# A change to a kernel

A Trainium2 kernel in raw Bass. Each change is traced through the code before it is run; then its result is given, and at the end why.

## The inputs

From the reference program:

~~~python
D_MODEL = 1024
BATCH = 1
SEQ = 512
DEPTH = 1
EPS = 1e-6
D_MIX = D_MODEL
GLA_HEADS = 4
GLA_DK = 64
GLA_DV = 128
GLA_WIDTH = GLA_HEADS * GLA_DV
GLA_QK_WIDTH = GLA_HEADS * GLA_DK
GLA_GATE_RANK = 16
GLA_GATE_NORMALIZER = 16.0
GLA_CHUNK = 64
SSD_HEADS = 8
SSD_HEAD_DIM = 64
SSD_WIDTH = SSD_HEADS * SSD_HEAD_DIM
SSD_GROUPS = 2
SSD_STATE = 64
SSD_CONV = 4
SSD_CHUNK = 128
SSD_BC_WIDTH = SSD_GROUPS * SSD_STATE
SSD_CONV_DIM = SSD_WIDTH + 2 * SSD_BC_WIDTH
IN_SIZES = (GLA_QK_WIDTH, GLA_QK_WIDTH, GLA_WIDTH, GLA_GATE_RANK, GLA_WIDTH,
            SSD_WIDTH, SSD_CONV_DIM, SSD_HEADS)
IN_TOTAL = (2 * GLA_QK_WIDTH + 2 * GLA_WIDTH + GLA_GATE_RANK
            + SSD_WIDTH + SSD_CONV_DIM + SSD_HEADS)
PEER_HEADS = 8
PEER_KEYS = 128
PEER_EXPERTS = PEER_KEYS * PEER_KEYS
PEER_TOPK = 16
PEER_DQ = 256
PEER_HALF = PEER_DQ // 2
PEER_BLOCK = 128
DEPTH_2 = 2
CHUNK = 64
N_A_LAYERS = DEPTH_2 // 2
N_B_LAYERS = DEPTH_2 - N_A_LAYERS
GMLP_BLOCK = 128
LN_EPS = 1e-5
def setup_inputs(seed=0):
    out = dict(first_inputs(seed))
    for name, value in second_inputs(seed + 1).items():
        if name != "x":
            out[name + "_2"] = value
    return out
def setup_inputs(seed=0):
    import zlib
    import numpy as np
    out = dict(_drawn_inputs(seed))
    spreads = {}
    factors = {'gla_norm_w': 3.313,
     'a_ln_b_2': 6.16,
     'ssd_conv_b': 3.333,
     'ssd_norm_w': 4.134,
     'norm_ffn_w': 3.382}
    for name, (base, spread) in spreads.items():
        noise = np.random.default_rng([zlib.crc32(name.encode()), seed]).standard_normal(out[name].shape)
        drawn = base * np.exp(spread * noise) if base else spread * noise
        out[name] = jnp.asarray(drawn.astype(out[name].dtype))
    for name, factor in factors.items():
        out[name] = (out[name] * factor).astype(out[name].dtype)
    return out
~~~

## The kernel

This version passes the check below. Parts that the changes do not touch are left out, as marked.

~~~python
import numpy as np
import concourse.bass as bass
from concourse import mybir
from contextlib import ExitStack
F32 = mybir.dt.float32
F32R = mybir.dt.float32r
I32 = mybir.dt.int32
U32 = mybir.dt.uint32
BF16 = mybir.dt.bfloat16
F16 = mybir.dt.float16
ALU = mybir.AluOpType
ACT = mybir.ActivationFunctionType
AX = mybir.AxisListType
T = 512
SP = 128
ND = T - SP
BW = 64
NB = ND // BW
NR = ND - 2 * BW
NL = 6
V_ORDER = list(range(128 - NL, 128)) + list(range(128 - NL))
EPS = 1e-6
LN_EPS = 1e-5
NEG = -3.0e38
GSCALE = 32768.0
COLS = {}
_n = 0
for _name, _k in (("mix", 8), ("ffn", 8), ("fin", 8), ("g2", 64), ("kv", 8), ("glab", 2), ("glan", 1),
                  ("cw", 24), ("cb", 6), ("dskip", 4), ("ssdn", 4), ("dtb", 1), ("alog", 1)):
    COLS[_name] = _n
    _n += _k
NVEC = _n
IN_A, IN_V, IN_Z, IN_G, W_OUT, W_Q, W_U, W_V = 0, 11, 15, 19, 23, 31, 47, 175
A_V, A_U, A_O, F0, W_K, W_V2, W_Q2, W_O2, F1, NT = 303, 311, 319, 327, 391, 399, 407, 415, 423, 487
LIN = (0, 1, 2, 3, 4)
XS = {"in": "DDDDDDDD", "out": "DDDDDDDD", "q": 16 * "D", "av": "DDDDDDDD", "ao": "DPPDPDPD", "up0": 16 * "D",
      "k": 16 * "D", "q2": "DDDDDDDD", "o2": "PPPPPPDD", "up1": 16 * "D"}
SUMS = (("in", 8), ("s0", 2), ("s1", 2), ("q", 8), ("fin", 8), ("av", 8),
        ("mo", 8), ("up0", 8), ("f0", 8), ("k", 8), ("o2", 8), ("up1", 8), ("f1", 8))
KEPT = ("in", "av", "up0", "k", "up1")
HALVED = ("q", "mo", "f0", "o2", "f1")
HALF = (slice(0, 256), slice(256, 512))
FIRST_SUMMED = ("q", "mo", "f0", "o2", "f1")
FIRST_ALL = ("q", "mo", "f0", "o2", "f1")
ALL_SUMMED = ("in", "s0", "s1", "fin", "av", "up0", "k", "up1")
class Counts:
    def __init__(self, i, n, sq, add, sb, rs, kept, spr, hf):
        self.i, self.n, self.sq, self.add, self.sb, self.rs, self.kept, self.spr = i, n, sq, add, sb, rs, kept, spr
        self.hf = hf
def sum_counts():
    out, i, sq, add, sb, rs, kept, spr, hf = {}, 0, 0, 0, 0, 0, 0, 0, 0
    for name, n in SUMS:
        two = name in HALVED
        out[name] = Counts(i, n, sq, add, sb, 2 if name in KEPT else rs % 2, kept, spr, hf)
        i, sq, add, sb, hf = i + 1 + two, sq + n + 2 * two, add + max(0, n - 2 - two + (name in FIRST_SUMMED + ALL_SUMMED) + (name in FIRST_ALL)), sb + n - 1, hf + 2 * two
        spr += 1 + two
        rs, kept = rs + (name not in KEPT), kept + (name in KEPT)
    return out
def build_program(nc, A, out):
    ctx = ExitStack()
    def sb(name, shape, dt=F32, scope=None):
        return (scope or ctx).enter_context(nc.sbuf_tensor(name, shape, dt))
    def sem(name):
        return ctx.enter_context(nc.semaphore(name))
    N = sum_counts()
    gA = nc.dram_tensor("gA_scratch", (128, 128, ND), F32, kind="Internal").ap()
    acD = nc.dram_tensor("ac_scratch", (8, T), F32, kind="Internal").ap()
    gG = nc.dram_tensor("gG_scratch", (NB - 2, 128, 128, BW), F32, kind="Internal").ap()
    hT = sb("hT", [128, 8, T])
    operand = ExitStack()
    Xh = sb("Xh", [128, 8, T], F32R, scope=operand)
    Xl = sb("Xl", [128, 8, T], F32R, scope=operand)
    operand.close()
    rows_ = ExitStack()
    vgt = sb("vg", [128, 4, 1024], scope=rows_)
    vat = sb("va", [128, 8, 512], scope=rows_)
    rows_.close()
    under = sb("under", [128, 2, 8, T])
    wraw = sb("wraw", [128, 4, 1024])
    wh = sb("wh", [128, 4, 1024], F32R)
    wl = sb("wl", [128, 4, 1024], F32R)
    tmpb = sb("tmpb", [128, 4, T])
    sqb = sb("sqb", [128, 2, T])
    sqdg = sb("sqdg", [128, 2, T])
    sqacc, dg = sqdg[:, 0, :], sqdg[:, 1, :]
    rsb = sb("rsb", [128, 3, T])
    rst4 = sb("rst4", [128, 3, 4])
    fing = sb("fing", [128, 8])
    ident = sb("ident", [128, 128])
    ones = sb("ones", [128, 128])
    iota = sb("iota", [128, 128])
    vec = sb("vec", [128, NVEC])
    warmb = sb("warmb", [128, 1])
    epsc = sb("epsc", [128, 1])
    leps = sb("leps", [128, 1])
    ps = [ctx.enter_context(nc.psum_tensor(f"ps{i}", [128, T], F32)) for i in range(8)]
    RS, RS4 = rsb[:, 2, :], rst4[:, 2, :]
    mixer = ExitStack()
    xs = sb("xs", [128, 6, T], scope=mixer)
    zs = sb("zs", [128, 4, T], scope=mixer)
    acT_ = sb("acT", [8, T], scope=mixer)
    ea1 = sb("ea1", [8, 1], scope=mixer)
    tri = sb("tri", [128, 128], scope=mixer)
    gmask = sb("gmask", [128, 128], I32, scope=mixer)
    qT = sb("qT", [128, 2, T], scope=mixer)
    kT = sb("kT", [128, 2, T], scope=mixer)
    GE = sb("GE", [128, 4, T], scope=mixer)
    eGl = sb("eGl", [128, 2, 8], scope=mixer)
    kendt = sb("kendt", [128, 4, 256], scope=mixer)
    gss = sb("gss", [128, 4, 4], scope=mixer)
    Xd = sb("Xd", [128, 4, T], scope=mixer)
    Ss = sb("Ss", [128, 4, 256], scope=mixer)
    scm = sb("scm", [128, 2, T], scope=mixer)
    ead = sb("ead", [128, 4, 4], scope=mixer)
    dtt = sb("dtt", [128, 4, 8], scope=mixer)
    act_ = sb("actok", [128, 4, 8], scope=mixer)
    dte = sb("dte", [128, 4, 8], scope=mixer)
    vt = sb("vt", [128, 4, T], scope=mixer)
    Sg = sb("Sg", [128, 2, 8, 128], scope=mixer)
    gs = sb("gs", [128, 4, T], scope=mixer)
    Xw, Bt = vt[:, 0:3, :], vt[:, 3, 0:384].rearrange("p (c n) -> p c n", n=128)
    LT = Sg[:, :, :, :].rearrange("p a c v -> p (a c v)").rearrange("p (h t) -> p h t", t=T)
    ce = gs
    misc = kendt[:, 0:2, :].rearrange("p a t -> p (a t)")
    gsq = kendt[:, :, :].rearrange("p a t -> p (a t)").rearrange("p (b t) -> p b t", t=T)
    gmf = kendt[:, 3, 0:128]
    w2 = dg[:, 0:256]
    mixer.close()
# ... lines 129 to 183 left out
    fo = sb("fo", [128, 8, T], scope=ff)
# ... lines 185 to 212 left out
    s_half = sem("s_half")
# ... lines 214 to 251 left out
    freed = {}
    def bank_free(pe, b):
        if b in freed:
            pe.wait_ge(*freed[b])
# ... lines 256 to 269 left out
    B_AU, B_AO = lin_banks(8), lin_banks(10)
    B_FU = {0: lin_banks(5) + [6, 5] + lin_banks(25), 1: None}
    B_FD = {0: lin_banks(18), 1: None}
    B_K = lin_banks(5) + [6, 5] + lin_banks(1)
    B_Q2 = [3] + [7] * 7
    B_O2 = [7, 2, 3, 0, 1, 4, 3, 0, 1, 2]
    B_FU[1], B_FD[1] = lin_banks(5) + [6, 5] + lin_banks(25), lin_banks(18)
    B_TOK = [[6, 7, 0, 1], [2, 3, 4, 5]]
    B_V2 = [[b for b in range(4) if b != B_K[7]] + [b for b in range(4) if b == B_K[7]], [7, 4, 5, 6]]
    def pe_linear(pe, tile0, ms, banks, x, done, xh=None, xl=None, kcs=8, t0=0, each=None, first=(),
                  beside=None, late=None, soon=False):
        xh, xl = xh or Xh, xl or Xl
        per = kcs // 8
        i = 0
        while i < len(ms):
            group = list(first) if i == 0 and first else [ms[i]]
            for g in group:
                bank_free(pe, banks[g])
            halves = i == 0 and per == 1 and x is not None and len(x) == 16
            if halves:
                first_halves(pe, tile0, group, banks, x, beside, late, soon)
            for q in range(0 if halves else per):
                for g in group:
                    pe.wait_ge(s_wl, tile0 + per * g + q + 1)
                for k in range(8):
                    kc = 8 * q + k
                    if i == 0 and x is not None:
                        pe.wait_ge(*x[kc])
                    for g in group:
                        s = (tile0 + per * g + q) % 4
                        cs = slice(k * 128, k * 128 + 128)
                        mm = three(pe, ps[banks[g]][:, t0:T], wh[:, s, cs], wl[:, s, cs], xh[:, kc, t0:T],
                                   xl[:, kc, t0:T], kc == 0, kc == kcs - 1)
                        if k == 7:
                            mm.then_inc(s_wuse, 1)
                    if each is not None:
                        each(group[-1], kc)
            if halves and late is not None:
                group.append(late)
            for g in group:
                freed[banks[g]] = done(g)
            i += len(group)
    SOON = ({3: (0, 1, 2)}, {1: (5,), 3: (6,), 5: (7,)})
    def first_halves(pe, tile0, group, banks, x, beside, late, soon):
        def chunk(g, hf, kc):
            ts, w, cs = HALF[hf], (tile0 + g) % 4, slice(kc * 128, kc * 128 + 128)
            if hf == 0 and kc == 0:
                pe.wait_ge(s_wl, tile0 + g + 1)
            mm = three(pe, ps[banks[g]][:, ts], wh[:, w, cs], wl[:, w, cs], Xh[:, kc, ts], Xl[:, kc, ts], kc == 0, kc == 7)
            if hf and kc == 7:
                mm.then_inc(s_wuse, 1)
        for hf in range(2):
            if hf and late is not None:
                if not soon:
                    bank_free(pe, banks[late])
                for k in (3, 4) if soon else (0, 1):
                    chunk(late, 0, k)
            for kc in range(8):
                pe.wait_ge(*x[8 * hf + kc])
                for g in group:
                    chunk(g, hf, kc)
                if hf == 0 and beside and kc in beside:
                    beside[kc](pe)
                if soon:
                    if (hf, kc) == (0, 3):
                        bank_free(pe, banks[late])
                    for k in SOON[hf].get(kc, ()):
                        chunk(late, 0, k)
                elif hf and late is not None and kc < 6:
                    chunk(late, 0, kc + 2)
# ... lines 340 to 352 stand in the diff
                    if hf == 0 and kc % 8 == 0:
# ... lines 354 to 368 stand in the diff
            s = n % 4
            pe.wait_ge(s_wl, n + 1)
            for k in range(2):
                kc = 2 * q + k
                if half == 0:
                    pe.wait_ge(*x[kc])
                for tc in range(4):
                    ts = slice(tc * 128, tc * 128 + 128)
                    ws = slice(k * 512, k * 512 + 512)
                    if kc == 0:
                        bank_free(pe, banks[tc])
                    mm = three(pe, ps[banks[tc]][:, :], Xh[:, kc, ts], Xl[:, kc, ts], wh[:, s, ws], wl[:, s, ws],
                               kc == 0, kc == 7)
                    if (k, tc) == (1, 3):
                        mm.then_inc(s_wuse, 1)
                    if (kc, tc) in beside:
                        beside[kc, tc](pe)
            if q == 3:
                for tc in range(4):
                    freed[banks[tc]] = done(tc)
            if each is not None:
                each(q)
    def sum_square(act, name, c, src, hf=None):
        a, ts = N[name], slice(0, T) if hf is None else HALF[hf]
        if c == 0:
            act.wait_ge(s_sum, a.i)
            act.activation(sqacc[:, :], src, ACT.Square).then_inc(s_sq, 1)
        else:
            if c >= 3:
                act.wait_ge(s_add, a.add + c - 2)
            act.activation(sqb[:, (a.sb + c - 1) % 2, ts], src, ACT.Square).then_inc(s_sq, 1)
    def sum_add(dve, name, c):
        a = N[name]
        k = a.add + c - 1
        dve.wait_ge(s_sq, a.sq + c + 1)
        dve.wait_ge(s_add, k)
        dve.tensor_tensor(sqacc[:, :], sqacc[:, :], sqb[:, (a.sb + c - 1) % 2, :], ALU.add).then_inc(s_add, 1)
    def first_half_add(dve, name):
        a, ts = N[name], HALF[0]
        for c in (6, 7) if name in FIRST_ALL else (6,):
            dve.wait_ge(s_sq, a.sq + c + 1)
            dve.wait_ge(s_add, a.add + c - 1)
            dve.tensor_tensor(sqacc[:, ts], sqacc[:, ts], sqb[:, (a.sb + c - 1) % 2, ts], ALU.add).then_inc(s_add, 1)
    def blocks_of(hf):
        return range(4) if hf is None else range(2 * hf, 2 * hf + 2)
    def root_pe(pe, name, b, hf=None, at=None):
        a, k = N[name], hf or 0
        if at is None or 0 in at:
            bank_free(pe, b)
        parts = [sqacc, sqb[:, (a.sb + a.n - 2) % 2, :]]
        if name in ALL_SUMMED or (hf == 0 and name in FIRST_ALL):
            parts = parts[:1]
            pe.wait_ge(s_add, a.add + a.n - 1)
        elif hf is None:
            pe.wait_ge(s_add, a.add + a.n - 2)
            pe.wait_ge(s_sq, a.sq + a.n)
        else:
            summed = hf == 0 and name in FIRST_SUMMED
            if not summed:
                parts.append(sqb[:, (a.sb + a.n - 3) % 2, :])
            pe.wait_ge(s_add, a.add + a.n - 3 + summed)
            pe.wait_ge(s_sq, a.sq + a.n + 2 * hf)
        for c in blocks_of(hf) if at is None else at:
            cs = slice(c * 128, c * 128 + 128)
            for p, part in enumerate(parts):
                mm = pe.matmul(ps[b][:, c:c + 1], part[:, cs], ones[:, 0:1], start=p == 0, stop=p == len(parts) - 1)
        if at is None or 3 in at:
            mm.then_inc(s_sum, 1)
            freed[b] = (s_root, a.i + k + 1)
    def root_beside(pe, name, b):
        return lambda m, kc: root_pe(pe, name, b, at=(2 * kc - 8, 2 * kc - 7)) if kc in (4, 5) else None
    def root_act(act, name, b, scale, hf=None):
        a, cs = N[name], slice(blocks_of(hf)[0], blocks_of(hf)[-1] + 1)
        act.wait_ge(s_sum, a.i + (hf or 0) + 1)
        act.activation(rst4[:, a.rs, cs], ps[b][:, cs], ACT.Sqrt, bias=epsc[:, 0:1], scale=scale).then_inc(s_root, 1)
    def root_dve(dve, name, hf=None):
        a, cs = N[name], slice(blocks_of(hf)[0], blocks_of(hf)[-1] + 1)
        dve.wait_ge(s_root, a.i + (hf or 0) + 1)
        dve.reciprocal(rst4[:, a.rs, cs], rst4[:, a.rs, cs]).then_inc(s_rec, 1)
    def spread_pe(pe, name, b, read, hf=None):
        a = N[name]
# ... lines 450 to 454 left out
        freed[b] = read
    def spread_keep_dve(dve, name, b):
        a = N[name]
# ... lines 458 to 477 left out
    def fold_hi(act, name, c, w, i0, hf=None):
        ts = slice(0, T) if hf is None else HALF[hf]
        act.activation(Xh[:, c, ts], hT[:, c, ts], ACT.Identity, scale=weight(w, i0 + c)).then_inc(s_xh, 1)
    def fold_lo(dve, name, c, w, i0, hf=None):
        ts, e = slice(0, T) if hf is None else HALF[hf], c + 8 * (hf or 0)
# ... lines 483 to 587 left out
    def turn_dt_pe(pe):
# ... lines 589 to 597 left out
        freed[b] = (s_sd, 2)
    def last_sums_pe(pe):
# ... lines 600 to 604 left out
        freed[b] = (s_sx, 2)
    def turn_b_pe(pe):
# ... lines 607 to 612 left out
        freed[b] = (s_sx, 4)
    def turn_x_pe(pe, tc):
# ... lines 615 to 620 left out
        freed[b] = (s_xd, 2 * tc + 1)
    def ssd_scores_pe(pe):
# ... lines 623 to 625 left out
        for c in range(4):
            cs = slice(c * 128, c * 128 + 128)
            for g in range(2):
                p = slice(64 * g, 64 * g + 64)
                mm = pe.matmul(ps[b[g]][:, cs], xs[p, 4, cs], xs[p, 5, cs], start=True, stop=True)
        mm.then_inc(s_xp, 1)
        for g in range(2):
            freed[b[g]] = (s_scm, g + 1)
    def ssd_states_pe(pe):
        pe.wait_ge(s_sx, 4)
        for c in range(3):
# ... lines 637 to 643 left out
            freed[b] = (s_ss2, 2 * c + 1)
    def ssd_pair_pe(pe, m):
        b, p = AUX[f"y{m}"], slice(64 * (m // 2), 64 * (m // 2) + 64)
# ... lines 647 to 652 left out
        for c in range(4):
            cs = slice(c * 128, c * 128 + 128)
            for i in range(2):
                h, op = 2 * m + i, slice(64 * i, 64 * i + 64)
                mm = pe.matmul(ps[b][op, cs], Xd[:, c, h * 64:(h + 1) * 64], LT[:, h % 4, cs], start=True, stop=(c == 0))
            for i in range(2):
                j, op = (2 * m + i) % 4, slice(64 * i, 64 * i + 64)
# ... lines 660 to 662 left out
        freed[b] = (s_yz, m + 1)
    def gla_turn_pe(pe):
        pe.wait_ge(s_gd, 6)
        for k in range(2):
            b = AUX[f"kt{k}"]
            bank_free(pe, b)
            for i in range(2):
                ts = slice((2 * k + i) * 128, (2 * k + i) * 128 + 128)
# ... lines 671 to 673 left out
            freed[b] = (s_kt, k + 1)
    def gla_scores_pe(pe):
        for m in range(2):
# ... lines 677 to 679 left out
            for tc in range(4):
                ts = slice(tc * 128, tc * 128 + 128)
                for i in range(2):
                    p = slice(64 * i, 64 * i + 64)
                    mm = pe.matmul(ps[b[i]][:, ts], kT[p, m, ts], qT[p, m, ts], start=True, stop=True)
            mm.then_inc(s_kp, 1)
            for i in range(2):
                freed[b[i]] = (s_ac, 2 * m + i + 1)
    def gla_states_pe(pe, tc):
# ... lines 689 to 693 left out
        for m in range(2):
            for q in range(2):
                for i in range(len(b)):
                    r = slice(64 * i, 64 * i + 64)
# ... lines 698 to 701 left out
        for i in range(len(b)):
            freed[b[i]] = (s_st, 2 * (2 * tc + i) + 2)
    def gla_use_pe(pe, tc):
        b = (AUX[f"u{tc}0"], AUX[f"u{tc}1"])
        ts = slice(tc * 128, tc * 128 + 128)
# ... lines 707 to 711 left out
        for m in range(2):
            ms = slice(m * 128, m * 128 + 128)
# ... lines 714 to 716 left out
            for i in range(2):
                c = 2 * tc + i
                for q in range(2):
                    p = slice(64 * q, 64 * q + 64)
# ... lines 721 to 723 left out
        for q in range(2):
            freed[b[q]] = (s_gr, 4 * tc + 3 + q)
    def gla_back_pe(pe, tc):
# ... lines 727 to 732 left out
        freed[b] = XL["out"][tc]
    def in_pe(pe):
# ... lines 735 to 737 left out
        def done(g):
            return (s_in, g + 1)
        def project(g):
            pe_linear(pe, IN_A, [g], B_INA, None, done)
        def project_z(m, each=None):
            pe_linear(pe, IN_Z, [m], B_TOK4, None, lambda g: (s_in, 12 + g), each=each)
        def within_v(q):
# ... lines 745 to 747 left out
            elif q == 1:
                ssd_scores_pe(pe)
            elif q == 2:
# ... lines 751 to 761 left out
        for c, gs in ((0, (0, 1)), (1, (0, 1)), (0, (2,)), (1, (2,)), *((c, (0, 1, 2)) for c in range(2, 8))):
            pe.wait_ge(*XL["in"][c])
            for g in gs:
                pe.wait_ge(s_wl, IN_A + g + 1)
                cs = slice(c * 128, c * 128 + 128)
                mm = three(pe, ps[B_INA[g]][:, :], wh[:, g, cs], wl[:, g, cs], Xh[:, c, :], Xl[:, c, :], c == 0, c == 7)
                if c == 7:
                    mm.then_inc(s_wuse, 1)
                    freed[B_INA[g]] = done(g)
# ... lines 771 to 777 left out
        for m in range(2):
# ... lines 779 to 782 left out
            freed[b] = (s_ga, 2 * m + 1)
# ... lines 784 to 814 left out
    def lt_act(act, h):
# ... lines 816 to 818 left out
        for c in range(4):
            cs = slice(c * 128, c * 128 + 128)
# ... lines 821 to 841 left out
    def in_act(act):
# ... lines 843 to 890 left out
        for g in range(2):
            p = slice(64 * g, 64 * g + 64)
# ... lines 893 to 979 left out
    def gate_sums_dve(dve, m):
# ... lines 981 to 984 left out
        for c in range(8):
            cs = slice(c * 64, c * 64 + 64)
# ... lines 987 to 1038 left out
    def ssd_norm_dve(dve, g):
        name = f"s{g}"
        a = N[name]
# ... lines 1042 to 1060 left out
    def in_dve(dve):
# ... lines 1062 to 1101 left out
        for c in range(4):
            cs = slice(c * 128, c * 128 + 128)
# ... lines 1104 to 1201 left out
        for tc in range(4):
            ts = slice(tc * 128, tc * 128 + 128)
            dve.wait_ge(s_xh, XH["out"][tc])
            dve.scalar_tensor_tensor(out=Xl[:, 0:4, ts], in0=ps[FT[tc]][:, :].rearrange("p (h t) -> p h t", h=4),
                                     scalar=col("glan"), in1=Xh[:, 0:4, ts].bitcast(F32), op0=ALU.mult,
                                     op1=ALU.subtract).then_inc(XL["out"][tc][0], 1)
    s_ho = sem("s_ho")
    def out_pe(pe):
        def part(g, n, kc):
            if n == 0:
                pe.wait_ge(s_wl, W_OUT + g + 1)
                bank_free(pe, B_OUT[g])
            s, cs = (W_OUT + g) % 4, slice(kc * 128, kc * 128 + 128)
            mm = three(pe, ps[B_OUT[g]][:, :], wh[:, s, cs], wl[:, s, cs], Xh[:, kc, :], Xl[:, kc, :], n == 0, n == 7)
            if n == 7:
                mm.then_inc(s_wuse, 1)
                freed[B_OUT[g]] = (s_ho, g + 1)
        chunks = (4, 5, 6, 7, 0, 1, 2, 3)
        for n in range(4):
            pe.wait_ge(*XL["out"][chunks[n]])
            part(0, n, chunks[n])
        for n in range(4):
            for g in (1, 2):
                part(g, n, chunks[n])
            if n == 2:
                gla_back_pe(pe, 0)
                gla_back_pe(pe, 1)
        gla_back_pe(pe, 2)
        gla_back_pe(pe, 3)
        for n in range(4):
            part(3, n, chunks[n])
        pe.wait_ge(*XL["out"][3])
        for n in range(4, 8):
            for g in range(3):
                part(g, n, chunks[n])
        for n in range(4, 8):
            part(3, n, chunks[n])
        pe_linear(pe, W_OUT, [4, 5], B_OUT, None, lambda g: (s_ho, g + 1))
        last_halves(pe, "q", W_OUT, B_OUT, lambda g: (s_ho, g + 1), q_read)
    def q_read(hf):
        return s_xt, XTK["q", 8 * hf + 7] + 1
    def second_root(name, read, root=1, spread=5):
        return {root: lambda pe: root_pe(pe, name, 5, 1), spread: lambda pe: spread_pe(pe, name, 7, read(1), 1)}
    def out_act(act):
        for n in range(4, 7):
            split_hi(act, W_OUT + n)
        for m in range(6):
            if m >= 3:
                split_hi(act, W_OUT + m + 4)
            act.wait_ge(s_ho, m + 1)
            sum_square(act, "q", m, hT[:, m, :])
        warm_sqrt(act)
        out_square_act(act, 0, 6)
        out_square_act(act, 0, 7)
        root_act(act, "q", 5, 1.0 / 1024, 0)
        split_hi(act, W_Q + 2)
        out_square_act(act, 1, 6)
    def out_square_act(act, hf, m):
        act.wait_ge(s_ho, 2 * hf + m + 1)
        sum_square(act, "q", m, hT[:, m, HALF[hf]], hf)
    def out_dve(dve):
        for m in range(6):
            dve.wait_ge(s_wuse, W_OUT + m + 1)
            dve.tensor_tensor(hT[:, m, :], hT[:, m, :], ps[B_OUT[m]][:, :], ALU.add).then_inc(s_ho, 1)
            if m >= 2:
                sum_add(dve, "q", m - 1)
        out_half_dve(dve, 0, 6)
        sum_add(dve, "q", 5)
        out_half_dve(dve, 0, 7)
        first_half_add(dve, "q")
        root_dve(dve, "q", 0)
        out_half_dve(dve, 1, 6)
    def half_done(e, name, hf, m, tiles):
        if hf == 0:
            e.wait_ge(s_half, N[name].hf + m - 5)
        else:
            e.wait_ge(s_wuse, tiles)
    def out_half_dve(dve, hf, m):
        ts = HALF[hf]
        half_done(dve, "q", hf, m, W_OUT + m + 1)
        dve.tensor_tensor(hT[:, m, ts], hT[:, m, ts], ps[B_OUT[2 * hf + m]][:, ts], ALU.add).then_inc(s_ho, 1)
    def out_pool(pool):
        for m in range(6):
            split_lo(pool, W_OUT + m + 4)
    s_kb = sem("s_kb")
    s_qe, s_qs, s_ss = sem("s_qe"), sem("s_qs"), sem("s_ss")
    s_top = sem("s_top")
    def top_count(m, tc, k):
        return 5 * (4 * m + tc) + k
    def query_sp(sp):
        for n in range(W_OUT + 4, W_OUT + 16):
            load_w(sp, n)
        sp.wait_ge(*XL["out"][3])
        sp.dma_start(kb[:, :, :], A["keysT"].rearrange("m p k -> p m k")).then_inc(s_kb, 16)
        for n in range(W_Q + 8, W_Q + 24):
            load_w(sp, n)
    def query_x_dve(dve):
        a = N["q"]
        for hf in range(2):
            ts = HALF[hf]
            dve.wait_ge(s_spr, a.spr + hf + 1)
            for c in range(8):
                x_tmp_free(dve, "q", 8 * hf + c)
                dve.scalar_tensor_tensor(out=x_tmp("q", 8 * hf + c)[:, ts], in0=hT[:, c, ts], scalar=col("ffn", c),
                                         in1=ps[6 + hf][:, ts], op0=ALU.mult, op1=ALU.mult).then_inc(s_xt, 1)
                if c:
                    query_lo(dve, hf, c - 1)
                if c == 7:
                    query_lo(dve, hf, 7)
                if hf == 0 and c == 1:
                    split_lo(dve, W_Q + 2)
                if hf == 0 and c == 3:
                    out_half_dve(dve, 1, 7)
            if hf == 0:
                root_dve(dve, "q", 1)
                split_lo(dve, W_Q + 3)
    def query_lo(e, hf, c):
        ts, n = HALF[hf], 8 * hf + c
        e.wait_ge(s_xh, XH["q"][n])
        e.tensor_tensor(Xl[:, c, ts], x_tmp("q", n)[:, ts], Xh[:, c, ts].bitcast(F32),
                        ALU.subtract).then_inc(XL["q"][n][0], 1)
    def query_x_act(act):
        act.wait_ge(s_half, N["q"].hf + 2)
        for hf in range(2):
            ts = HALF[hf]
            if hf:
                act.wait_ge(s_wuse, W_Q)
            for c in range(8):
                n = 8 * hf + c
                act.wait_ge(s_xt, XTK["q", n] + 1)
                act.activation(Xh[:, c, ts], x_tmp("q", n)[:, ts], ACT.Copy).then_inc(s_xh, 1)
                if n == 3:
                    out_square_act(act, 1, 7)
                if n == 5:
                    split_hi(act, W_Q + 3)
                if n == 7:
                    root_act(act, "q", 5, 1.0 / 1024, 1)
    def score_bank(m):
        return 5 + m % 3
    def score_pe(pe, m):
        b = score_bank(m)
        pe.wait_ge(s_qe, m + 1)
        if m == 0:
            pe.wait_ge(s_kb, 16)
        bank_free(pe, b)
        for tc in range(4):
            ts = slice(tc * 128, tc * 128 + 128)
            mm = pe.matmul(ps[b][:, ts], qb[:, m % 2, ts], kb[:, m, :], start=True, stop=True)
        mm.then_inc(s_qs, 1)
        freed[b] = (s_ss, m + 1)
# ... lines 1352 to 1424 left out
    def second_dve(dve, tc, part):
# ... lines 1426 to 1483 left out
        elif part == 9:
            equal(1)
            times(1)
        elif part == 10:
            total(0)
            total(1)
        elif part == 11:
# ... lines 1491 to 1510 left out
    def gate_pe(pe, i):
# ... lines 1512 to 1521 left out
        freed[b] = (s_gb, i // 4 + 1)
    def up_pe(pe):
# ... lines 1524 to 1529 left out
        for m in range(128):
            pe_linear(pe, W_U, [m], B_U, None, lambda g: (s_gl, g + 1), t0=SP, each=each)
            if m in TURN:
# ... lines 1533 to 1539 left out
                freed[b] = (s_it, 3 * tc)
            if m == ROWTURN:
                x3 = fetch[0].rearrange("p (c t) -> p c t", t=128)
                pe.wait_ge(s_rsum, 128 // SP)
                for half in range(2):
# ... lines 1545 to 1549 left out
                    freed[b] = (s_rx, half + 1)
# ... lines 1551 to 1562 left out
    def up_act(act):
        for m in range(128):
# ... lines 1565 to 1580 left out
            if m in TURN:
                tc = TURN[m]
                act.wait_ge(s_itp, tc)
                ts = slice(tc * 128 - SP, tc * 128 + 128 - SP)
# ... lines 1585 to 1641 left out
    def gate_parts_dve(dve, tc):
        ts = slice(tc * 128 - SP, tc * 128 + 128 - SP)
# ... lines 1644 to 1685 left out
    def up_sp(sp):
        for m in range(128):
# ... lines 1688 to 1696 left out
            if m == 15:
                for s in range(128 // SP):
                    rows, cs = slice(SP * s, SP * s + SP), slice(SP * s, SP * s + SP)
# ... lines 1700 to 1703 left out
            if m in STORE:
# ... lines 1705 to 1707 left out
                for piece in (2 * i, 2 * i + 1):
                    bs = slice(8 * piece, 8 * piece + 8)
# ... lines 1710 to 1746 left out
    def down_three(pe, half, tc, m, start, stop):
        w, ts, cs = (W_V + m) % 4, slice(tc * 128, tc * 128 + 128), slice(half * 512, half * 512 + 512)
        return three(pe, ps[down_bank(half, tc)][:, :], Hh[:, m % 3, ts], Hl[:, m % 3, ts], wh[:, w, cs], wl[:, w, cs], start,
                     stop)
    def down_last_pe(pe, half, tc):
# ... lines 1752 to 1757 left out
        freed[down_bank(half, tc)] = (s_tok, 3 * half + tc + 1)
# ... lines 1759 to 1768 left out
    def down_fold_pe(pe, half):
# ... lines 1770 to 1772 left out
        for dc in range(4 * half, 4 * half + 4):
# ... lines 1774 to 1777 left out
            freed[b] = (s_hp, dc + 1)
# ... lines 1779 to 1909 left out
    def fin_dve(dve):
        a = N["fin"]
# ... lines 1912 to 1921 left out
    def both_roots_dve(dve):
        a = N["av"]
# ... lines 1924 to 1926 left out
        dve.tensor_tensor(rst4[:, a.rs, :], rst4[:, a.rs, :], rst4[:, N["fin"].rs, :], ALU.mult).then_inc(s_rec, 1)
# ... lines 1928 to 1955 left out
    def gating_pe(pe, g):
# ... lines 1957 to 1965 left out
        freed[b] = (s_gt, 2 * g + 1)
    def gmlp_pe(pe):
# ... lines 1968 to 1970 left out
        for m in range(8):
            pe_linear(pe, A_U, [m], B_AU, None, lambda g: (s_ue, g + 1))
            if m == 0:
                spread_pe(pe, "av", 5, (s_kept, N["av"].kept + 1))
# ... lines 1975 to 1978 left out
    def gmlp_act(act):
# ... lines 1980 to 1982 left out
        a = N["av"]
# ... lines 1984 to 2028 left out
    def last_act(act, name, tile0, banks, dst, s, hf, m):
        ts, b = HALF[hf], banks[2 * hf + m]
# ... lines 2031 to 2033 left out
    def gmlp_dve(dve):
# ... lines 2035 to 2054 left out
        dve.wait_ge(s_kept, N["av"].kept + 1)
# ... lines 2056 to 2086 left out
    HG = {"mo": 0, "f0": 32, "o2": 64, "f1": 96}
    def hg_read(name):
        return lambda hf: (s_hg, HG[name] + 16 * hf + 15)
    def add_norm_dve(dve, name, src, i0, nxt=None, w=None, w0=0, beside={}, copied=None, early=(), halves=2):
        a = N[name]
        for hf in range(halves):
            ts, n0 = HALF[hf], HG[name] + 16 * hf
# ... lines 2094 to 2112 left out
    def fold_norm_act(act, name, w, i0, used, beside, tile0):
        before = {"up0": "mo", "k": "f0", "up1": "o2"}[name]
        if before == "f0":
            act.wait_ge(s_wuse, used)
        else:
            act.wait_ge(s_half, N[before].hf + 2)
        for hf in range(2):
# ... lines 2120 to 2131 left out
    s_fo = {l: sem(f"s_fo{l}") for l in range(2)}
    s_xg = sem("s_xg")
    TURNED_H, TURNED_X, COPIED_A, COPIED_D = (41, 42, 45, 47), (43, 44, 46, 48), 24, 16
    def last_tile(n):
        return slice(256 + 128 * (n // 2), 384 + 128 * (n // 2))
    def h_bank(bd, n):
        return ([b for b in LIN if b not in bd[6:10]][0], bd[6], bd[7], 7)[n]
    def x_bank(bd, n):
        return (bd[8], 6, bd[9], h_bank(bd, 0))[n]
    def h_turn_pe(pe, bd, n):
        b = h_bank(bd, n)
# ... lines 2143 to 2147 left out
        freed[b] = (s_pa, COPIED_A + n) if n else (s_pd, COPIED_D + 1)
    def x_turn_pe(pe, bd, n):
        b = x_bank(bd, n)
        bank_free(pe, b)
        pe.wait_ge(s_xg, 4 * (n % 2) + 4)
        for c in range(4):
            mm = pe.transpose(ps[b][:, c * 128:(c + 1) * 128], fo[:, 4 * (n % 2) + c, last_tile(n)], ident[:, :])
        mm.then_inc(s_tp, 1)
    def tail_pe(pe, bd):
        a = N["f1"]
# ... lines 2158 to 2160 left out
        h_turn_pe(pe, bd, 0)
        h_turn_pe(pe, bd, 1)
# ... lines 2163 to 2165 left out
        pe.wait_ge(s_sq, a.sq + a.n + 2)
# ... lines 2167 to 2170 left out
        x_turn_pe(pe, bd, 0)
        x_turn_pe(pe, bd, 1)
        h_turn_pe(pe, bd, 2)
        x_turn_pe(pe, bd, 2)
        h_turn_pe(pe, bd, 3)
        x_turn_pe(pe, bd, 3)
    def x_scale_act(act, c):
        act.activation(fo[:, c, HALF[1]], fo[:, c, HALF[1]], ACT.Identity, scale=col("g2", 56 + c)).then_inc(s_xg, 1)
    def h_copy_act(act, bd, n):
        act.wait_ge(s_tp, TURNED_H[n])
        act.activation(tmpb[:, n, :], ps[h_bank(bd, n)][:, :], ACT.Copy).then_inc(s_pa, 1)
    def second_add_dve(dve):
        a, ts = N["f1"], HALF[1]
        dve.wait_ge(s_sq, a.sq + 9)
        dve.wait_ge(s_add, a.add + 7)
        dve.tensor_tensor(sqacc[:, ts], sqacc[:, ts], sqb[:, (a.sb + 5) % 2, ts], ALU.add).then_inc(s_add, 1)
    def tail_dve(dve, bd):
        a = N["f1"]
        dve.wait_ge(s_tp, TURNED_H[0])
        dve.tensor_copy(tmpb[:, 0, :], ps[h_bank(bd, 0)][:, :]).then_inc(s_pd, 1)
# ... lines 2191 to 2193 left out
        for n in range(4):
# ... lines 2195 to 2197 left out
            dve.scalar_tensor_tensor(out=tmpb[:, n, :], in0=ps[x_bank(bd, n)][:, :],
# ... lines 2199 to 2210 left out
    def ffn_pe(pe, layer):
        up, sq_ = "up0" if layer == 0 else "up1", "f0" if layer == 0 else "f1"
        for half in range(2):
            t0 = ffn_tile(layer, half, False, 0)
            bu = B_FU[layer][16 * half:16 * half + 16]
            bd = B_FD[layer][8 * half:8 * half + 8 + 2 * half]
            done = lambda g, half=half: (s_fe[layer], 16 * half + g + 1)
            if half == 0:
                pe_linear(pe, t0, [0, 1, 2, 3], bu, XL[up], done, first=(0, 1, 2),
                          beside=second_root(*(("mo", hg_read("mo")) if layer == 0 else ("o2", hg_read("o2")))), late=3, soon=True)
                pe_linear(pe, t0, [4], bu, None, done)
                pe_linear(pe, t0, [5], bu, None, done, each=root_beside(pe, up, 5))
                spread_pe(pe, up, 7, (s_kept, N[up].kept + 1))
                pe_linear(pe, t0, list(range(6, 16)), bu, None, done)
            else:
                pe_linear(pe, t0, list(range(16)), bu, None, done)
            x = [(s_fl[layer], 16 * half + c + 1) for c in range(16)]
            down = lambda g, half=half: (s_fo[layer], 8 * half + g + 1)
            pe_linear(pe, t0 + 16, list(range(8 - 2 * half)), bd, x, down, xh=Fh, xl=Fl, kcs=16)
        last_halves(pe, sq_, t0 + 16, bd, down, hg_read(sq_), xh=Fh, xl=Fl, kcs=16)
        if layer:
            tail_pe(pe, bd)
    def ffn_act(act, layer):
        up, sq_ = "up0" if layer == 0 else "up1", "f0" if layer == 0 else "f1"
        for half in range(2):
            t0 = ffn_tile(layer, half, False, 0)
            bu = B_FU[layer][16 * half:16 * half + 16]
            bd = B_FD[layer][8 * half:8 * half + 8 + 2 * half]
# ... lines 2239 to 2249 left out
                act.activation(tmpb[:, k % 4, :], tmpb[:, k % 4, :], ACT.Square).then_inc(s_fr[layer], 1)
            for m in range(8 - 2 * half):
                for q in range(2):
                    split_hi(act, t0 + 16 + 2 * m + q + 4)
                if half == 0:
                    act.wait_ge(s_wuse, t0 + 16 + 2 * m + 2)
                    act.activation(fo[:, m, :], ps[bd[m]][:, :], ACT.Copy).then_inc(s_fo[layer], 1)
                else:
                    act.wait_ge(s_fo[layer], 8 + m + 1)
                    sum_square(act, sq_, m, fo[:, m, :])
        warm_sqrt(act)
        def square(hf, m):
            act.wait_ge(s_fo[layer], 8 + 2 * hf + m + 1)
            sum_square(act, sq_, m, fo[:, m, HALF[hf]], hf)
        root = lambda hf: root_act(act, sq_, 5, 1.0 / 1024, hf)
        square(0, 6)
        square(0, 7)
        root(0)
        if layer == 0:
            split_hi(act, W_K)
            def second_6():
                square(1, 6)
                split_hi(act, W_K + 2)
            def second_7():
                square(1, 7)
                split_hi(act, W_K + 3)
            fold_norm_act(act, "k", "kv", 0, t0 + 16, {0: lambda: split_hi(act, W_K + 1), 2: second_6, 4: second_7,
                                                       7: lambda: root(1)}, W_K)
        else:
            for c in range(6):
                x_scale_act(act, c)
            square(1, 6)
            x_scale_act(act, 6)
            square(1, 7)
            x_scale_act(act, 7)
            root(1)
            h_copy_act(act, bd, 1)
            h_copy_act(act, bd, 2)
            h_copy_act(act, bd, 3)
    def ffn_dve(dve, layer):
        up, sq_ = "up0" if layer == 0 else "up1", "f0" if layer == 0 else "f1"
        root_dve(dve, up)
        spread_keep_dve(dve, up, 7)
        dve.wait_ge(s_kept, N[up].kept + 1)
        for half in range(2):
            t0 = ffn_tile(layer, half, False, 0)
            bu = B_FU[layer][16 * half:16 * half + 16]
            bd = B_FD[layer][8 * half:8 * half + 8 + 2 * half]
            def low(m):
                k = 16 * half + m
                dve.wait_ge(s_fr[layer], 2 * k + 2)
                dve.tensor_tensor(Fl[:, m, :], tmpb[:, k % 4, :], Fh[:, m, :].bitcast(F32),
                                  ALU.subtract).then_inc(s_fl[layer], 1)
            for m in range(16):
                k = 16 * half + m
                dve.wait_ge(s_wuse, t0 + m + 1)
                if k >= 4:
                    dve.wait_ge(s_fl[layer], k - 3)
                dve.scalar_tensor_tensor(out=tmpb[:, k % 4, :], in0=ps[bu[m]][:, :], scalar=0.0, in1=RS, op0=ALU.max,
                                         op1=ALU.mult).then_inc(s_fe[layer], 1)
                if m:
                    low(m - 1)
            low(15)
            if half:
                for m in range(6):
                    dve.wait_ge(s_wuse, t0 + 16 + 2 * m + 2)
                    dve.wait_ge(s_fo[layer], m + 1)
                    dve.tensor_tensor(fo[:, m, :], fo[:, m, :], ps[bd[m]][:, :], ALU.add).then_inc(s_fo[layer], 1)
                    if m >= 2:
                        sum_add(dve, sq_, m - 1)
        def last(hf, m):
# ... lines 2321 to 2327 stand in the diff
        first_half_add(dve, sq_)
        root_dve(dve, sq_, 0)
        if layer == 0:
            def second_6():
                last(1, 6)
                split_lo(dve, W_K + 1)
            def second_root_k():
                root_dve(dve, sq_, 1)
                split_lo(dve, W_K + 3)
            add_norm_dve(dve, sq_, fo, 24, "k", "kv", 0,
                         {0: lambda: split_lo(dve, W_K), 2: second_6, 3: lambda: split_lo(dve, W_K + 2),
                          4: lambda: last(1, 7), 7: second_root_k})
            for c in range(1, 8):
                sum_add(dve, "k", c)
        else:
            add_norm_dve(dve, sq_, fo, 56, beside={0: lambda: last(1, 6), 2: lambda: second_add_dve(dve),
                                                   6: lambda: last(1, 7)}, halves=1)
            tail_dve(dve, bd)
    s_ke, s_ve, s_qq = sem("s_ke"), sem("s_ve"), sem("s_qq")
    s_bd, s_bm = [sem("s_bd0"), sem("s_bd1")], sem("s_bm")
    s_asp, s_scr, s_neg, s_ex, s_wt = (sem(n) for n in ("s_sc", "s_scr", "s_neg", "s_ex", "s_wt"))
    s_tp, s_pa, s_pd = sem("s_tp"), sem("s_pa"), sem("s_pd")
    s_ov, s_at, s_oe = sem("s_ov"), sem("s_at"), sem("s_oe")
    OFF = (0, 128, 384, 768)
    JOF = (0, 512, 1024, 896)
    S_A, S_B, S_O = (0, 1), (2, 3), 6
    READ = ((0, 3, 0, 0), (1, 3, 1, 0), (0, 2, 2, 0), (0, 0, 2, 384), (0, 1, 0, 0), (1, 2, 3, 0), (1, 0, 3, 384),
            (1, 1, 1, 0))
    READ_0 = ((0, 3, 0, 0), (0, 2, 2, 0), (0, 0, 2, 384), (0, 1, 0, 0), (1, 3, 1, 0), (1, 2, 3, 0), (1, 0, 3, 384),
              (1, 1, 1, 0))
    def bias_of(p):
        return tmpb[:, 2 * (p % 2):2 * (p % 2) + 2, :]
    def bias_sp(sp, p):
        if p == 0:
            sp.wait_ge(s_fl[0], 32)
        if p >= 2:
            sp.wait_ge(s_scr, 8 * (p - 1))
        sp.dma_start(bias_of(p), A["relb"][2 * p:2 * p + 2, :, :].rearrange("h p t -> p h t")).then_inc(s_bd[p % 2], 16)
    def att_sp(sp):
        for n in range(W_K + 8, W_V2 + 8):
            load_w(sp, n)
        bias_sp(sp, 0)
        bias_sp(sp, 1)
        for n in range(W_V2 + 8, W_V2 + 16):
            load_w(sp, n)
        for m in range(8):
            load_w(sp, W_Q2 + m + 8)
            if 1 <= m <= 6:
                bias_sp(sp, m + 1)
        for n in range(W_O2 + 8, W_O2 + 16):
            load_w(sp, n)
    def bias_pool(pool, p):
        pool.wait_ge(s_bd[p % 2], 16 * (p // 2 + 1))
        pool.memset(bias_of(p)[0:64, :, 448:512], -1e30).then_inc(s_bm, 1)
        pool.wait_ge(s_bm, p + 1)
    def att_pool(pool):
        for n in range(W_K + 4, W_V2 + 11):
            split_lo(pool, n)
        bias_pool(pool, 0)
        bias_pool(pool, 1)
        pool.wait_ge(s_qq, 2)
        split_lo(pool, W_V2 + 11)
        pool.wait_ge(s_wt, 10)
        for m in range(8):
            split_lo(pool, W_Q2 + m + 4)
            pool.wait_ge(s_wl, W_Q2 + m + 5)
            if 1 <= m <= 6:
                bias_pool(pool, m + 1)
        for c in range(6):
            x_lo(pool, "o2", c, qTs[:, c, :])
        for n in range(W_O2 + 4, W_O2 + 10):
# ... lines 2399 to 2401 left out
    def att_scores_pe(pe, p, part):
# ... lines 2403 to 2406 left out
        banks = S_B if part == 1 else last_banks(p) if part == 2 else S_A
        for b in banks:
            bank_free(pe, b)
        for I, o in (((3, 0),), ((2, 0), (0, 384)), ((1, 0),))[part]:
            n = 128 * (I + 1)
            for i in range(2):
                r = 64 * i
                mm = pe.matmul(ps[banks[i]][:, o:o + n], qTs[r:r + 64, p, I * 128:(I + 1) * 128], kTs[r:r + 64, p, 0:n],
                               start=True, stop=True)
        mm.then_inc(s_asp, 1)
        for i in range(2):
            read = ((1, 2), (4, 7), (5, 8)) if p else ((1, 5), (3, 7), (4, 8))
            freed[banks[i]] = (s_scr, 8 * p + read[part][i])
# ... lines 2420 to 2455 left out
    def att_turn_pe(pe, p):
        for k, (i, blocks) in enumerate(ATT_TURN):
# ... lines 2458 to 2467 left out
            freed[b] = (s_pd, 2 * p + k // 2 + 1) if k % 2 else (s_pa, 3 * p + k // 2 + 1)
# ... lines 2469 to 2487 left out
    def att_values_pe(pe, p, Js=(0, 1, 2, 3)):
# ... lines 2489 to 2502 left out
        freed[S_O] = (s_at, p + 1) if p < 6 else XL["o2"][p]
# ... lines 2504 to 2509 left out
    def o2_part_pe(pe, gs, kcs):
        for kc in kcs:
            pe.wait_ge(*XL["o2"][kc])
            for g in gs:
# ... lines 2514 to 2516 left out
                s, cs = (W_O2 + g) % 4, slice(kc * 128, kc * 128 + 128)
                mm = three(pe, ps[B_O2[g]][:, :], wh[:, s, cs], wl[:, s, cs], Xh[:, kc, :], Xl[:, kc, :], kc == 0, kc == 7)
                if kc == 7:
                    mm.then_inc(s_wuse, 1)
                    freed[B_O2[g]] = (s_oe, g + 1)
    def att_pe(pe):
        pe_linear(pe, W_K, [0, 1, 2, 3], B_K, XL["k"], lambda g: (s_ke, g + 1), first=(0, 1, 2),
                  beside=second_root("f0", hg_read("f0")), late=3)
        pe_linear(pe, W_K, [4], B_K, None, lambda g: (s_ke, g + 1))
        pe_linear(pe, W_K, [5], B_K, None, lambda g: (s_ke, g + 1), each=root_beside(pe, "k", 5))
        spread_pe(pe, "k", 7, (s_kept, N["k"].kept + 1))
# ... lines 2528 to 2550 left out
    def att_act(act):
        a = N["k"]
# ... lines 2553 to 2608 left out
    def att_dve(dve):
        root_dve(dve, "k")
        spread_keep_dve(dve, "k", 7)
        dve.wait_ge(s_kept, N["k"].kept + 1)
# ... lines 2613 to 2623 left out
        for ts in (HALF[1], HALF[0]):
# ... lines 2625 to 2646 left out
    def sync_program(sp):
# ... lines 2648 to 2655 left out
        for c in range(8):
            sp.wait_ge(s_hg, HG["f1"] + 2 * c + 2)
            sp.dma_start(ov[:, c, :], hT[:, c, HALF[0]]).then_inc(s_out, 16)
# ... lines 2659 to 2784 left out
~~~

## The check

Each version is built for the chip and then run in the instruction-level simulator with its race detector on. The run must end, and the outputs must be finite and agree with the reference within bounds. A version can fail by a data race, a semaphore race, a deadlock, NaN or inf, wrong values, a read of memory that it has not written, or a refusal by the build. The simulator fills memory that was never written with NaN and refuses most reads of bytes that still belong to an earlier tile.

## Change 1, to the kernel above

~~~diff
--- before.py
+++ after.py
@@ -340,13 +340,17 @@
         if late is not None:
             for kc in range(8):
                 chunk(late, 1, kc)
+    def half_bank(name, hf, m):
+        return 6 if (name, m) == ("f0", 6) else 2 * hf + m
     def last_halves(pe, name, tile0, banks, done, read, root=5, spread=(6, 7), xh=None, xl=None, kcs=8):
         xh, xl = xh or Xh, xl or Xl
         per = kcs // 8
+        whole = half_bank(name, 1, 6) == 6
         for hf in range(2):
-            ts = HALF[hf]
-            for m in (6, 7):
-                b = banks[2 * hf + m]
+            for m in (7,) if whole and hf else (6, 7):
+                both = whole and m == 6
+                ts = slice(0, T) if both else HALF[hf]
+                b = banks[half_bank(name, hf, m)]
                 bank_free(pe, b)
                 for kc in range(kcs):
                     n, cs = tile0 + per * m + kc // 8, slice(kc % 8 * 128, kc % 8 * 128 + 128)
@@ -354,15 +358,19 @@
                         pe.wait_ge(s_wl, n + 1)
                     mm = three(pe, ps[b][:, ts], wh[:, n % 4, cs], wl[:, n % 4, cs], xh[:, kc, ts], xl[:, kc, ts], kc == 0,
                                kc == kcs - 1)
-                    if hf and kc % 8 == 7:
+                    if (hf or both) and kc % 8 == 7:
                         mm.then_inc(s_wuse, 1)
-                    if hf and m == 6 and kc == per + 1 + (name in FIRST_ALL):
+                    if hf and m == (7 if whole else 6) and kc == per + 1 + (name in FIRST_ALL):
                         root_pe(pe, name, root, 0)
-                    if hf and m == 6 and kc == per + 5:
+                    if hf and m == (7 if whole else 6) and kc == per + 5:
                         spread_pe(pe, name, spread[0], read(0), 0)
-                if hf == 0:
+                if both:
+                    freed[b] = done(8)
+                elif hf == 0:
                     mm.then_inc(s_half, 1)
-                freed[b] = done(2 * hf + m)
+                    freed[b] = done(7)
+                else:
+                    freed[b] = done(2 + m)
     def pe_linear_tok(pe, tile0, half, banks, x, done, each=None, beside={}):
         for q in range(4):
             n = tile0 + 4 * half + q
@@ -2321,7 +2329,7 @@
             ts = HALF[hf]
             half_done(dve, sq_, hf, m, t0 + 16 + 2 * m + 2)
             dve.wait_ge(s_fo[layer], m + 1)
-            dve.tensor_tensor(fo[:, m, ts], fo[:, m, ts], ps[bd[2 * hf + m]][:, ts], ALU.add).then_inc(s_fo[layer], 1)
+            dve.tensor_tensor(fo[:, m, ts], fo[:, m, ts], ps[bd[half_bank(sq_, hf, m)]][:, ts], ALU.add).then_inc(s_fo[layer], 1)
         last(0, 6)
         sum_add(dve, sq_, 5)
         last(0, 7)
~~~

### Trace

1. The diff, in order.
 - New `half_bank(name, hf, m)` returns 6 for `("f0", 6)` and `2 * hf + m` otherwise.
 - In `last_halves`, `whole` is set for f0. The m loop becomes `(7,)` for f0's second half. `both` widens `ts` to 0:T for m = 6, and `b` comes from `half_bank`.
 - The `s_wuse` increment now also fires when `both`.
 - The hosts of `root_pe` and `spread_pe` move from m = 6 to m = 7 for f0.
 - The tail is rewritten: `s_half` is incremented only on the `elif hf == 0` arm, and `freed` takes `done(8)`, `done(7)` or `done(2 + m)`.
 - In `ffn_dve.last`, the PSUM operand is picked with `half_bank(sq_, hf, m)`.

2. Which calls take the new path? For f0, `half_bank("f0", 1, 6) == 6`, so `whole` is true. For q, mo, o2 and f1 the value is 2 + 6 = 8, so `whole` is false and the m loops stay (6, 7) twice. Only the layer-0 down projection's last pass changes shape. Its chunk order becomes (hf 0, m 6, all 512 columns), (hf 0, m 7, 0:256), (hf 1, m 7, 256:512).

3. Banks for f0. `bd = B_FD[layer][8 * half:8 * half + 8 + 2 * half]` has ten entries for half 1. `pe_linear` takes indices 0 to 5, and `last_halves` now takes 6, 7 and 9. Index 8 goes unused. The m = 6 output is 512 fp32 columns, which is 2 KiB and one bank, so the matmul is legal. DVE reads `bd[6]` for both (0, 6) and (1, 6), which is where PE writes them. The indices agree on both sides.

4. Weight tiles. With kcs = 16, per = 2, m = 6 uses tiles tile0 + 12 and tile0 + 13. `s_wuse` rises at kc 7 and kc 15, which is twice in the `both` pass. In hf 0, m 7 adds nothing, since `hf or both` is false. In hf 1, m 7 adds two. The total is four, as before, in tile order. DVE's `last(1, 6)` waits for t0 + 16 + 14, which the `both` pass meets. The `s_wl` waits keep the condition `hf == 0 and kc % 8 == 0`, which covers m = 6 and m = 7 once each. This holds.

5. `freed` values. In layer 0 half 1, `down(g)` is `(s_fo[0], 8 + g + 1)`. `s_fo[0]` reaches 8 from the ACT copies of half 0 and 14 after six DVE adds. It then goes to 15 at `last(0, 6)`, 16 at `last(0, 7)`, 17 at `last(1, 6)` and 18 at `last(1, 7)`. `done(8)` = 17 names the second read of `bd[6]`, `done(7)` = 16 names the read of `bd[7]`, and `done(2 + 7)` = 18 names the read of `bd[9]`. All three are right.

6. For the other four names, hf 0 with m = 6 now stores `done(7)` where it stored `done(6)`. That is a later count on the same semaphore. Could this stricter wait close a cycle? In f1, `h_turn_pe(pe, bd, 1)` reuses `bd[6]` and would wait for `s_fo[1]` at 16. DVE reaches that in `last(0, 7)`, which needs only PE's hf 0 work, already issued by then. `last_halves` itself does not reuse index 6 in its hf 1 passes, which use indices 8 and 9. The stricter wait is harmless on the printed lines.

7. `s_half`, the semaphore of the first halves. Before the change each name in `HALVED` raised it twice, by m 6 and by m 7 in hf 0. `sum_counts` agrees with `hf + 2 * two`. Walking `SUMS`: q has hf = 0, mo has 2, f0 has 4, o2 has 6 and f1 has 8. The diff leaves `sum_counts` alone.

8. What raises `s_half` in f0 now? For hf 0, m 6, `both` is true, so the arm `freed[b] = done(8)` is taken and `mm.then_inc(s_half, 1)` is skipped. For hf 0, m 7, the `elif` arm adds one. For hf 1, m 7, the `else` arm adds none. After q and mo the value is 4, and after all of f0's passes it is 5.

9. What waits on it? `ffn_dve.last` calls `half_done(dve, sq_, hf, m, ...)`, which for hf 0 runs `e.wait_ge(s_half, N[name].hf + m - 5)`. For f0 and m = 6 the threshold is 4 + 1 = 5. That is met, though only by m 7's increment, which arrives after m 6's matmuls have completed because matmuls complete in order. For m = 7 the threshold is 4 + 2 = 6. The function is printed, unchanged, and has no exception for f0.

10. Can the sixth increment come from anywhere else? The next calls of `last_halves` are o2's and then f1's, later in PE's program. PE must first finish f0's `last_halves`. In hf 1, m 7, at kc = per + 1 + 1 = 4, it issues `root_pe(pe, "f0", root, 0)`. f0 is in `FIRST_ALL`, so this waits for `s_add` at a.add + 7. The count a.add + 7 comes from the c = 7 trip of `first_half_add`, which stands after `last(0, 7)` on DVE. That trip also waits for `s_sq` at a.sq + 8, from ACT's `square(0, 7)`. ACT's square in turn waits for `s_fo[0]` at 8 + 7 + 1 = 16, which is `last(0, 7)`'s own increment.

11. The cycle is therefore closed. DVE in `last(0, 7)` waits for `s_half` ≥ 6. PE is held in `root_pe` for an add that DVE issues later. ACT is held at `square(0, 7)` for DVE. Could some omitted line add one to `s_half`? The printed thresholds fit exactly two increments per halved name from `last_halves`, and an extra one would have released earlier waits too soon. The body of gmlp's call is left out, but the printed wait `N[before].hf + 2` in `fold_norm_act` matches the same count.

12. The remaining hunks. The `root_pe` and `spread_pe` hosts at (hf 1, m 7), kc 4 and kc 7, fall inside the 16-trip loop, so each is issued once. With fewer matmuls in front of them they are reached earlier, but they carry their own waits. The 512-column write and DVE's read of `bd[6]` are ordered, since DVE's (0, 6) read follows m 7's increment.

13. Weighing. Banks, tile counts and `freed` counts are consistent, and no unordered access was found before the stop. The lost `s_half` increment starves `last(0, 7)` of f0 on every schedule. The forecast is that DVE, ACT and PE stop for ever near the end of the first FFN layer.

Verdict before the run: it deadlocks (chance of passing: 4 in 100).

### Result

The version deadlocked.

~~~text
DeadlockException: Deadlock detected!
simulate(): machine quiescent with 31 timeline(s) still parked — deadlock:
  core 0 I-11610: parked on SemWait { wait: SyncWait { sync_type: semaphore, id: 124, ant_name: Some("s_half"), wait_mode: sem_ge_imm, wait_value: Some(6), wait_reg: None }, receive_overhead_ns: 11 }
  core 0 I-1707: parked on SemWait { wait: SyncWait { sync_type: semaphore, id: 111, ant_name: Some("s_wl"), wait_mode: sem_ge_imm, wait_value: Some(392), wait_reg: None }, receive_overhead_ns: 0 }
  core 0 I-23890: parked on SemWait { wait: SyncWait { sync_type: semaphore, id: 118, ant_name: Some("s_add"), wait_mode: sem_ge_imm, wait_value: Some(51), wait_reg: None }, receive_overhead_ns: 29 }
  core 0 I-3357: parked on SemWait { wait: SyncWait { sync_type: semaphore, id: 111, ant_name: Some("s_wl"), wait_mode: sem_ge_imm, wait_value: Some(395), wait_reg: None }, receive_overhead_ns: 8 }
[cut]
~~~

## Trying a fix

Steps 8 to 11 found this: the wait for `s_half` at 6 is f0's `last(0, 7)`, against a final count of 5, and `s_add` at 51 is `root_pe`, 44 + 7. The wait and `sum_counts` must match one increment; the merged pass already signals `s_wuse`.

~~~diff
--- before.py
+++ after.py
@@ -53,5 +53,5 @@
         two = name in HALVED
         out[name] = Counts(i, n, sq, add, sb, 2 if name in KEPT else rs % 2, kept, spr, hf)
-        i, sq, add, sb, hf = i + 1 + two, sq + n + 2 * two, add + max(0, n - 2 - two + (name in FIRST_SUMMED + ALL_SUMMED) + (name in FIRST_ALL)), sb + n - 1, hf + 2 * two
+        i, sq, add, sb, hf = i + 1 + two, sq + n + 2 * two, add + max(0, n - 2 - two + (name in FIRST_SUMMED + ALL_SUMMED) + (name in FIRST_ALL)), sb + n - 1, hf + 2 * two - (name == "f0")
         spr += 1 + two
         rs, kept = rs + (name not in KEPT), kept + (name in KEPT)
@@ -1281,6 +1281,7 @@
         out_half_dve(dve, 1, 6)
     def half_done(e, name, hf, m, tiles):
-        if hf == 0:
-            e.wait_ge(s_half, N[name].hf + m - 5)
+        whole = half_bank(name, 1, 6) == 6
+        if hf == 0 and not (whole and m == 6):
+            e.wait_ge(s_half, N[name].hf + m - 5 - whole)
         else:
             e.wait_ge(s_wuse, tiles)
~~~

For f0, `last(0, 6)` now waits for `s_wuse` at the end of tile 13, and `last(0, 7)` for `s_half` at 5. o2 then starts from 5 and f1 from 7, as the increments do. The later release of `bd[6]`, at `s_fo[0]` = 17, needs no later matmul. The remaining risk is a left-out line that counts `s_half` without `N`, or a hazard the stop hid. A pass is likely. Chance of passing: 88 in 100.

The patched version passed the check.

The run confirms that both hunks together pass; neither ran alone, and the patched version was not run on a chip. The patch cures the fault and keeps the 512-column pass.

The forecast's "needs no later matmul" is false: `last(1, 6)` stands behind `root_dve(dve, sq_, 0)`, which needs the `root_pe` matmuls placed in the later m = 7 pass. PE issues those before the K projection's banks. The forecast's left-out-line risk did not show.

## Why change 1 failed

The rule comes from the code: a wait above every reachable count never ends. The Trainium skill's page on debugging hangs lists unsatisfiable semaphore waits as a cause, so a chip would hang too (not run).

Before the change, both first-half passes raised `s_half`. The base in `sum_counts` has to fall as well, or o2 would wait for 7 and 8 while only 6 and 7 came.

The trace in hindsight. The forecast of a deadlock was right, and steps 8 to 10 decided it.

Step 12 has a false side remark: "With fewer matmuls in front of them they are reached earlier". The hosts at kc 4 and 7 of the first second-half pass follow 32 kc trips before and after the change, and 16 of those are now 512 columns wide instead of 256.

Step 11 argued partly about left-out lines when it asked whether another increment exists; the result settles that none arrived. The passing run of the patched version agrees with step 6's harmless stricter `freed` wait and with the bank choices of step 3.

To carry over. When two passes that each signal a counting semaphore are merged, recount the increments against every printed threshold, including the base offsets that later users of the same semaphore take from a shared table.
